# A change to a kernel

A Trainium2 kernel in raw Bass. Each change is traced through the code before it is run; then its result is given, and at the end why.

## The inputs

From the reference program:

~~~python
D_MODEL = 2048
BATCH = 1
SEQ = 256
DEPTH = 1
HEAD_DIM = 128
N_HEAD_SLOTS = 8
DILATED_GROUPS = ((128, 1), (512, 4), (2048, 16))
N_GROUPS = len(DILATED_GROUPS)
ATTN_WIDTH = N_HEAD_SLOTS * HEAD_DIM
POOL_WINDOWS = (2, 4, 8, 16)
N_POOL_GROUPS = len(POOL_WINDOWS)
POOL_WIDTH = D_MODEL // 2
POOL_GROUP = POOL_WIDTH // N_POOL_GROUPS
N_BRANCHES = 2
SPLIT_SIZES = (N_GROUPS * ATTN_WIDTH,
               N_GROUPS * ATTN_WIDTH,
               N_GROUPS * ATTN_WIDTH,
               ATTN_WIDTH,
               POOL_WIDTH,
               POOL_WIDTH,
               N_BRANCHES * D_MODEL)
IN_WIDTH = sum(SPLIT_SIZES)
DEEPNORM_ALPHA = (2.0 * DEPTH) ** 0.25
DEEPNORM_BETA = (8.0 * DEPTH) ** -0.25
LN_EPS = 1e-5
NEG_INF = -1e30
kernel_name = "hybrid_dilated_attn_pool_gated_deepnorm"
_drawn_inputs = setup_inputs
def setup_inputs(seed: int = 0) -> dict:
    key = jax.random.key(seed)
    ks = jax.random.split(key, 11)
    f32 = jnp.float32
    x = jax.random.normal(ks[0], (BATCH, SEQ, D_MODEL), f32)
    w_in = jax.random.normal(ks[1], (DEPTH, D_MODEL, IN_WIDTH), f32) * D_MODEL ** -0.5
    b_gate = jax.random.normal(ks[2], (DEPTH, N_BRANCHES * D_MODEL), f32) * 0.02
    w_pool = jax.random.normal(ks[3], (DEPTH, N_POOL_GROUPS, POOL_GROUP, POOL_GROUP), f32) * POOL_GROUP ** -0.5
    pool_scale = 1.0 + 0.02 * jax.random.normal(ks[4], (DEPTH, POOL_WIDTH), f32)
    w_proj_attn = jax.random.normal(ks[5], (DEPTH, ATTN_WIDTH, D_MODEL), f32) * ATTN_WIDTH ** -0.5 * DEEPNORM_BETA
    w_proj_pool = jax.random.normal(ks[6], (DEPTH, POOL_WIDTH, D_MODEL), f32) * POOL_WIDTH ** -0.5 * DEEPNORM_BETA
    w_out = jax.random.normal(ks[7], (DEPTH, D_MODEL, D_MODEL), f32) * D_MODEL ** -0.5 * DEEPNORM_BETA
    ln_gamma = 1.0 + 0.02 * jax.random.normal(ks[8], (DEPTH, D_MODEL), f32)
    ln_beta = 0.02 * jax.random.normal(ks[9], (DEPTH, D_MODEL), f32)
    return {"x": x, "w_in": w_in, "b_gate": b_gate, "w_pool": w_pool, "pool_scale": pool_scale,
            "w_proj_attn": w_proj_attn, "w_proj_pool": w_proj_pool, "w_out": w_out,
            "ln_gamma": ln_gamma, "ln_beta": ln_beta}
def setup_inputs(seed=0):
    import zlib
    import numpy as np
    out = dict(_drawn_inputs(seed))
    spreads = {}
    factors = {'b_gate': 8.0,
     'pool_scale': 8.0,
     'w_proj_attn': 3.109,
     'ln_gamma': 2.862,
     'ln_beta': 2.783}
    for name, (base, spread) in spreads.items():
        noise = np.random.default_rng([zlib.crc32(name.encode()), seed]).standard_normal(out[name].shape)
        drawn = base * np.exp(spread * noise) if base else spread * noise
        out[name] = __import__('jax').numpy.asarray(drawn.astype(out[name].dtype))
    for name, factor in factors.items():
        out[name] = (out[name] * factor).astype(out[name].dtype)
    return out
~~~

## The kernel

This version passes the check below. Parts that the changes do not touch are left out, as marked.

~~~python
from contextlib import ExitStack
import numpy as np
import concourse.bass as bass
from concourse import mybir
F32 = mybir.dt.float32
F32R = mybir.dt.float32r
ALU = mybir.AluOpType
ACT = mybir.ActivationFunctionType
P = 128
SEQ = 256
D_MODEL = 2048
HEADS = 8
HEAD_DIM = 128
DILATED = ((128, 1), (512, 4), (2048, 16))
GROUPS = len(DILATED)
POOL_WINDOWS = (2, 4, 8, 16)
POOL_GROUP = 256
POOL_WIDTH = D_MODEL // 2
POOL_TILES = POOL_WIDTH // P
POOL_STEPS = 4
POOL_COEFS = POOL_STEPS + 1
LN_EPS = 1e-5
ALPHA = 2.0 ** 0.25
SCALE = HEAD_DIM ** -0.5
NEG_INF = -1e30
TT = SEQ // P
KT = D_MODEL // P
OT = D_MODEL // P
HALF = KT // 2
CHUNK = KT * P
RING = 3
AHEAD = 2
WARM_UP = 8
KEEP_UP = 10
PIECES = tuple((k, k + 2) for k in range(0, KT, 2))
ABREAST = RING
SIDE_BY_SIDE = 6
BY_CHUNK = 3
APART = (ABREAST - 1, ABREAST)
PIECE_COLS = SEQ + ABREAST * P
A_STEPS = HEADS
B_STEPS, B_CHUNKS = 4, 12
QK, V_GROUP, V_CHUNKS, V_TILES = 2 * GROUPS, 4, 4, 6
A_BANKED = QK + 3
def groups_by(h):
    return -(-GROUPS * (h + 1) // V_GROUP)
def has_values(h):
    return groups_by(h) > groups_by(h - 1)
def a_chunks(h):
    return A_BANKED + V_CHUNKS * has_values(h)
def z_attn_at(h):
    return QK + V_CHUNKS if has_values(h) else QK + 2
def u_pool_at(h):
    return z_attn_at(h) + 1 if has_values(h) else QK
def z_pool_at(h):
    return u_pool_at(h) + 1
def turns_at(h):
    return z_attn_at(h) - 1
START = [sum(a_chunks(h) for h in range(before)) for before in range(A_STEPS + 1)]
POOL_MAP = START[A_STEPS]
BANKED = [A_BANKED * h + (j if j < QK else max(j - (a_chunks(h) - A_BANKED), QK))
          for h in range(A_STEPS) for j in range(a_chunks(h))]
def value_runs(group):
    first = group * V_GROUP % V_TILES
    fits = min(V_GROUP, V_TILES - first)
    runs = [(0, first, fits)] + ([(fits, 0, V_GROUP - fits)] if fits < V_GROUP else [])
    return [tuple(P * tile for tile in run) for run in runs]
B_FIRST = POOL_MAP + 1
C_FIRST = B_FIRST + B_STEPS * B_CHUNKS
CHUNKS = C_FIRST + OT
BLOCK = 512
ROWS = 5
BLOCKS = D_MODEL // BLOCK
BLOCK_CHUNKS = OT // BLOCKS
BLOCK_KT = KT // BLOCK_CHUNKS
FROM = 1
SCORES_AFTER, SOFTMAX_SUM = QK, QK + 1
VALUE_PARTS = [TT * sum(len(value_runs(g)) for g in range(before)) for before in range(groups_by(A_STEPS - 1) + 1)]
KEYS = SEQ + (GROUPS - 1) * P
PT_BANKS = 2
PAD = 16
LINE = 512
FIRST_TOGETHER, A_TOGETHER, B_TOGETHER = 2, 1, 1
assert all(dilation % TT == 0 for _, dilation in DILATED[1:])
TOKENS = np.arange(SEQ).reshape(P, TT).T.reshape(-1)
def banked(n, j):
    c = n + j
    return BANKED[c] if c < POOL_MAP else A_STEPS * A_BANKED + c - B_FIRST
def bank_of(n, j):
    c = n + j
    return BANKED[c] % 2 if c < POOL_MAP else c % 2
def banked_per(n):
    return B_CHUNKS
def layer_kernel(nc, first_d, x_d, stream_d, bias_d, scale_d, gamma_d, rows_d, row_kind_d, ident_d, mask_d,
                 coef_d, inv_d, beta_d, out_d):
    with ExitStack() as ctx:
        def sem(name):
            return ctx.enter_context(nc.semaphore(name))
        def psum(name, shape):
            return ctx.enter_context(nc.psum_tensor(name, shape, F32))
        arena = ctx.enter_context(nc.sbuf_tensor("arena", [P, 206 * 256], F32))
        del arena
        base = nc.sbuf_base - 206 * 1024
        base = (base + 31) // 32 * 32
        def place(at, items):
            made = []
            for name, shape, dt in items:
                made.append(nc.alloc_sbuf_tensor_at(name, [P] + shape, dt, offset=at))
                at += 4 * int(np.prod(shape))
            return at, made
# ... lines 111 to 124 left out
        at, (ya,) = place(at_ya, [("ya", [HEADS, 2, SEQ], F32R)])
        at_p = at
        at, (p_hi, p_lo) = place(at_p, [("p_hi", [POOL_TILES, SEQ], F32R),
                                        ("p_lo", [POOL_TILES, SEQ], F32R)])
        at_szp = at + skew
        at, (szp, corr, gate_f, th_gate, gate, mixed_f, sum_f) = place(at_szp, [
            ("szp", [POOL_TILES, SEQ], F32), ("corr", [2, SEQ], F32), ("gate_f", [2, SEQ], F32),
            ("th_gate", [2, SEQ], F32), ("gate", [2, SEQ], F32), ("mixed_f", [SEQ], F32),
            ("sum_f", [SEQ], F32)])
# ... lines 134 to 144 left out
        _, (first_raw,) = place(at_ya + 2048, [("first_raw", [KT * PIECE_COLS], F32)])
        assert at_ya + 2048 + KT * PIECE_COLS * 4 <= at_phase
        _, (zeros,) = place(at_ya, [("zeros", [512], F32R)])
        end_b, (yp, merged) = place(at_phase + (base - at_phase) % LINE, [
            ("yp", [POOL_TILES, 2, SEQ], F32R), ("merged", [OT, 2, SEQ], F32R)])
        _, (yp_f,) = place(end_b - 2 * 2 * SEQ * 4, [("yp_f", [2, 2 * SEQ], F32)])
        _, (res,) = place(at_p, [("res", [TT, D_MODEL], F32)])
        _, (gamma, rows) = place(at_ya, [("gamma", [D_MODEL], F32), ("rows", [D_MODEL], F32)])
        _, (rows_hi, rows_signed) = place(at_phase, [
            ("rows_hi", [D_MODEL], F32), ("rows_signed", [D_MODEL], F32)])
        _, (shift_rows, row_parts) = place(at_szp, [
            ("shift_rows", [TT, P], F32R), ("row_parts", [D_MODEL], F32R)])
        _, (last_hi, last_lo, beta, shifted) = place(base, [
            ("last_hi", [CHUNK], F32R), ("last_lo", [CHUNK], F32R), ("beta", [D_MODEL], F32),
            ("shifted", [2, BLOCK], F32)])
        _, (corr_pair, pair_f) = place(at_szp, [("corr_pair", [2, SEQ], F32), ("pair_f", [2, SEQ], F32)])
# ... lines 161 to 167 left out
        def block_sum(c, t):
            return (value_ps, mixed_ps)[t] if c % 2 == 0 else attn_ps[:, (2 + t) * 512:(3 + t) * 512]
        HALF_BLOCK = BLOCK // 2
        def last_sum(h):
            return attn_ps[:, 3 * 512:3 * 512 + HALF_BLOCK] if h == 0 else mixed_ps[:, 0:HALF_BLOCK]
        def norm_shift(c):
            return attn_ps[:, c * 512:(c + 1) * 512] if c < 2 else proj_ps[:, c - 2, :]
# ... lines 175 to 182 left out
        x_lo_done = sem("x_lo_done")
        hi_split = sem("hi_split")
        lo_split = sem("lo_split")
        chunk_done = sem("chunk_done")
        act_evac = sem("act_evac")
        tanh_done = sem("tanh_done")
        proj_free = sem("proj_free")
        bias_ready = sem("bias_ready")
        qk_split = sem("qk_split")
        scores_ready = sem("scores_ready")
        max_ready = sem("max_ready")
        exp_done = sem("exp_done")
        probs_ready = sem("probs_ready")
        v_hi_done = sem("v_hi_done")
        v_split = sem("v_split")
        pt_ready = sem("pt_ready")
        pt_hi_done = sem("pt_hi_done")
        pt_split = sem("pt_split")
        mixed_ready = sem("mixed_ready")
        mixed_corr_done = sem("mixed_corr_done")
        mixed_free = sem("mixed_free")
        y_split = sem("y_split")
        pool_split = sem("pool_split")
        pool_ready = sem("pool_ready")
        yp_f_ready = sem("yp_f_ready")
        yp_hi_done = sem("yp_hi_done")
        yp_split = sem("yp_split")
        merged_split = sem("merged_split")
        first_rows_done = sem("first_rows_done")
        last_rows_done = sem("last_rows_done")
        rows_added = sem("rows_added")
        rows_split = sem("rows_split")
        row_turned = sem("row_turned")
        shift_rows_ready = sem("shift_rows_ready")
        norm_shift_ready = sem("norm_shift_ready")
        vec = sem("vec")
        var_ready = sem("var_ready")
        std_ready = sem("std_ready")
        shift_ready = sem("shift_ready")
        out_ready = sem("out_ready")
        out_landed = sem("out_landed")
        N_CONSTS = 6
        CONSTS = 16 * N_CONSTS
        block = ctx.enter_context(nc.Block())
        def piece_cols(q):
            return slice(PIECES[q][0] * P, PIECES[q][1] * P)
        def piece_raw(q):
            return first_raw[:, PIECES[q][0] * PIECE_COLS:PIECES[q][1] * PIECE_COLS]
        def piece_x(q):
            before, upto = PIECES[q]
            return piece_raw(q)[:, 0:(upto - before) * SEQ].rearrange("p (k s) -> p k s", s=SEQ)
        def piece_w(q):
            before, upto = PIECES[q]
            return piece_raw(q)[:, (upto - before) * SEQ:(upto - before) * PIECE_COLS].rearrange(
                "p (n c) -> p n c", n=ABREAST)
        def parts_of(q):
            return [slice(n, n + 1) for n in range(ABREAST)] if q < BY_CHUNK else [slice(0, ABREAST)]
        def x_parts_of(q):
            before, upto = PIECES[q]
            return [slice(k, k + 1) for k in range(before, upto)] if q == 0 else [slice(before, upto)]
        def x_parts_done(k):
            q = k // (PIECES[0][1] - PIECES[0][0])
            return k + 1 if q == 0 else PIECES[0][1] + q
        def parts_done(n, q):
            return q * ABREAST + n + 1 if q < BY_CHUNK else BY_CHUNK * (ABREAST - 1) + q + 1
        def apart(j):
            return attn_ps[:, (j - APART[0]) * 512:(j - APART[0] + 1) * 512]
        def landed(eng, n, j, i, per):
            eng.wait_ge(raw_landed[(n + j) % RING], 16 * ((n + j) // RING) + i * (16 * per // RING))
        @block.sync
        def _(sp):
            def load(slot, chunk):
                sp.dma_start(w_raw[:, slot, :], stream_d[chunk, :, :]).then_inc(raw_landed[slot], 16)
            for q, (before, upto) in enumerate(PIECES):
                lies = slice(P * before * PIECE_COLS, P * upto * PIECE_COLS)
                sp.dma_start(piece_raw(q), first_d[lies].rearrange("(p c) -> p c", p=P)).then_inc(piece_landed[q], 16)
            for slot in range(RING):
                load(slot, RING + slot)
            for dst, src in ((mask[:, :, :], mask_d), (ident[:, :], ident_d), (coef[:, :], coef_d),
                             (gate_bias[:, :], bias_d), (pool_scale[:, :], scale_d), (inv[:, :, :], inv_d)):
                sp.dma_start(dst, src).then_inc(consts_landed, 16)
            whole = (CHUNKS - RING) // RING
            with sp.Fori(1, whole) as i:
                for j in range(RING):
                    sp.wait_ge(lo_split, i * (2 * RING) + 2 * (j + 1))
                    sp.dma_start(w_raw[:, j, :],
                                 stream_d[bass.ds(i * RING + (RING + j), 1), :, :]
                                 .rearrange("a p n -> (a p) n")).then_inc(raw_landed[j], 16)
            for n in range(RING * (whole + 1), CHUNKS):
                sp.wait_ge(lo_split, 2 * (n - RING + 1))
                load(n % RING, n)
            for n in range(TT * BLOCKS):
                sp.wait_ge(out_ready, n + 1)
                t, cols = n // BLOCKS, slice(n % BLOCKS * BLOCK, (n % BLOCKS + 1) * BLOCK)
                sp.dma_start(out_d[t, :, cols], res[:, t, cols]).then_inc(out_landed, 16)
            sp.wait_ge(out_landed, 16 * TT * BLOCKS)
        @block.tensor
        def _(pe):
            mm, turn = nc.tensor.matmul, nc.tensor.transpose
            def product(out, a_hi, a_lo, b_hi, b_lo, first=True, last=True):
                mm(out, a_hi, b_hi, start=first, stop=False)
                mm(out, a_hi, b_lo, start=False, stop=False)
                return mm(out, a_lo, b_hi, start=False, stop=last)
            def k_tiles(slot, ks, moving, lo_count=None):
                for k in ks:
                    bank, tile, first, last = moving(k)
                    mm(bank, w_hi[:, slot, k * P:(k + 1) * P], tile.rearrange("p a s -> p (a s)"),
                       start=first, stop=False)
                if lo_count is not None:
                    pe.wait_ge(lo_split, lo_count)
                for k in ks:
                    bank, tile, first, last = moving(k)
                    done = mm(bank[:, SEQ:2 * SEQ], w_lo[:, slot, k * P:(k + 1) * P], tile[:, 0, :],
                              start=False, stop=last)
                return done
            def chunk(n, j, i, per, moving, together=A_TOGETHER, between=None):
                slot = (n + j) % RING
                for half in range(2):
                    count = 2 * (n + j) + half + 1 + i * (2 * per)
                    pe.wait_ge(hi_split if together > 1 else lo_split, count)
                    for k in range(half * HALF, (half + 1) * HALF, together):
                        lo_first = together > 1 and k == half * HALF
                        done = k_tiles(slot, range(k, k + together), moving, count if lo_first else None)
                    if half == 0 and between is not None:
                        between()
                done.then_inc(chunk_done, 1)
            def next_bank(n, j, i):
                pe.wait_ge(proj_free, FROM + banked(n, j) + i * banked_per(n))
            def from_x(bank):
                return lambda k: (proj_ps[:, bank, :], xt[:, k, :, :], k == 0, k == KT - 1)
            def first_bank(n):
                return apart(n) if n in APART else proj_ps[:, n, :]
            def first_part(n, q):
                bank, ks = first_bank(n), range(*PIECES[q])
                pe.wait_ge(piece_hi_done, parts_done(n, q))
                for k in ks:
                    pe.wait_ge(x_lo_done, x_parts_done(k))
                    mm(bank, w_hi[:, n, k * P:(k + 1) * P], xt[:, k, :, :].rearrange("p a s -> p (a s)"),
                       start=(k == 0), stop=False)
                pe.wait_ge(piece_lo_done, parts_done(n, q))
                for k in ks:
                    done = mm(bank[:, SEQ:2 * SEQ], w_lo[:, n, k * P:(k + 1) * P], xt[:, k, 0, :],
                              start=False, stop=(k == KT - 1))
                return done
            def first_chunks():
                for q in range(SIDE_BY_SIDE):
                    for n in range(ABREAST):
                        first_part(n, q)
                for n in range(ABREAST):
                    for q in range(SIDE_BY_SIDE, len(PIECES)):
                        done = first_part(n, q)
                    done.then_inc(chunk_done, 1)
# ... lines 335 to 441 left out
            def from_y(k):
                bank, kk = k // HALF, k % HALF
                return (attn_ps[:, bank * 512:(bank + 1) * 512], (ya, yp)[bank][:, kk, :, :],
                        kk == 0, kk == HALF - 1)
# ... lines 446 to 456 left out
            def out_weights(n, part):
                return (last_hi, last_lo)[part][:, :] if n == CHUNKS - 1 else (w_hi, w_lo)[part][:, n % RING, :]
            def out_products(n, kk, t):
                c, k = (n - C_FIRST) // BLOCK_CHUNKS, (n - C_FIRST) % BLOCK_CHUNKS * BLOCK_KT + kk
                cols, tokens = slice(kk * BLOCK, (kk + 1) * BLOCK), slice(t * P, (t + 1) * P)
                if k == 0 and c >= 2:
                    pe.wait_ge(rows_added, TT * (c - 2) + t + 1)
                return product(block_sum(c, t)[:, :], merged[:, k, 0, tokens], merged[:, k, 1, tokens],
                               out_weights(n, 0)[:, cols], out_weights(n, 1)[:, cols], k == 0, k == KT - 1)
# ... lines 466 to 481 left out
            for h in range(2):
                pe.wait_ge(rows_added, (TT + 2, TT * 3)[h])
                for k in range(KT):
                    n, kk = CHUNKS - BLOCK_CHUNKS + k // BLOCK_KT, k % BLOCK_KT
# ... lines 486 to 491 left out
            pe.wait_ge(shift_ready, 1)
            turn(value_ps[0:ROWS, 0:P], shift_parts[:, 1, 0:ROWS], ident[:, :]).then_inc(row_turned, 1)
            pe.wait_ge(rows_split, 1)
            pe.wait_ge(shift_rows_ready, 1)
# ... lines 496 to 499 left out
        def _(act):
            activation = nc.scalar.activation
            def hi_part(slot, half):
                cols = slice(half * HALF * P, (half + 1) * HALF * P)
                activation(w_hi[:, slot, cols], w_raw[:, slot, cols], ACT.Copy).then_inc(hi_split, 1)
            def split_hi(n, j, i, per):
                landed(act, n, j, i, per)
                if n or j >= RING or per:
                    act.wait_ge(chunk_done, FROM + n + j - AHEAD + i * per)
                for half in range(2):
                    hi_part((n + j) % RING, half)
            def correction(n, j, i, per, pair=False, own_bank=False):
                act.wait_ge(chunk_done, FROM + n + j + 1 + i * per)
                if pair:
                    act.wait_ge(proj_free, FROM + banked(n, j) - 2 + i * banked_per(n))
                    activation(corr_pair[:, :, :], proj_pair[:, :, SEQ:2 * SEQ], ACT.Copy).then_inc(act_evac, 1)
                else:
                    b = bank_of(n, j)
                    source = (apart(n + j) if own_bank else proj_ps[:, b, :])[:, SEQ:2 * SEQ]
                    activation(corr[:, b, :], source, ACT.Copy).then_inc(act_evac, 1)
                act.wait_ge(proj_free, FROM + banked(n, j) + i * banked_per(n))
            for q, (before, upto) in enumerate(PIECES):
                act.wait_ge(piece_landed[q], 16)
                for k in x_parts_of(q):
                    activation(xt[:, k, 0, :], piece_x(q)[:, k.start - before:k.stop - before, :],
                               ACT.Copy).then_inc(x_hi_done, 1)
                for n in parts_of(q):
                    activation(w_hi[:, n, piece_cols(q)], piece_w(q)[:, n, :], ACT.Copy).then_inc(piece_hi_done, 1)
            act.sem_inc(hi_split, 2 * ABREAST)
            def exp_probs(i):
                act.wait_ge(max_ready, i + 1)
                for t in range(TT):
                    activation(s_sb[:, t, :], s_sb[:, t, :], ACT.Exp, bias=nmax[:, t:t + 1], scale=SCALE,
                               accum_out=den[:, t:t + 1]).then_inc(exp_done, 1)
            def v_hi_parts(i):
                act.wait_ge(chunk_done, FROM + START[i] + z_attn_at(i))
                for t in range(TT):
                    for source, dst, width in value_runs(groups_by(i) - 1):
                        activation(v_hi[:, t, dst:dst + width], v_ps[t][:, source:source + width],
                                   ACT.Copy).then_inc(v_hi_done, 1)
            def pt_hi_parts(i):
                for b in range(PT_BANKS):
                    act.wait_ge(pt_ready, i * PT_BANKS + b + 1)
                    activation(pt[:, b, 0, :], attn_ps[:, b * 512:(b + 1) * 512],
                               ACT.Copy).then_inc(pt_hi_done, 1)
            def head(i, first):
                for j in range(a_chunks(i)):
# ... lines 547 to 557 left out
                    if j in (z_attn_at(i), z_pool_at(i)):
                        act.wait_ge(proj_free, FROM + banked(n, 0) + 1)
                        z = int(j == z_pool_at(i))
                        activation(th_gate[:, z, :], gate_f[:, z, :], ACT.Tanh, scale=0.5).then_inc(tanh_done, 1)
            def mix_correction(i):
                act.wait_ge(mixed_ready, i + 1)
                activation(mixed_corr[:, :], mixed_ps[:, SEQ:2 * SEQ], ACT.Copy).then_inc(mixed_corr_done, 1)
            for i in range(A_STEPS - 1):
                head(i, i == 0)
                mix_correction(i)
            head(A_STEPS - 1, False)
            split_hi(POOL_MAP, AHEAD, 0, 0)
            act.wait_ge(chunk_done, FROM + POOL_MAP + 1)
            act.dma_start(res[:, :, :], x_d).then_inc(tail_landed, 16)
            mix_correction(A_STEPS - 1)
            for g in range(POOL_TILES // 2):
                act.wait_ge(yp_f_ready, g + 1)
                activation(yp[:, 2 * g:2 * g + 2, 0, :],
                           yp_f[:, g % 2, :].rearrange("p (m s) -> p m s", m=2), ACT.Copy).then_inc(yp_hi_done, 1)
            act.wait_ge(bias_ready, 1)
            with act.Fori(0, B_STEPS) as i:
                for j in range(B_CHUNKS):
                    split_hi(B_FIRST, j + AHEAD, i, B_CHUNKS)
                    correction(B_FIRST, j, i, B_CHUNKS, pair=j % 3 == 2)
                    if j % 3 < 2:
                        act.wait_ge(proj_free, FROM + banked(B_FIRST, j) + 1 + i * B_CHUNKS)
                        activation(th_gate[:, j % 3, :], gate_f[:, j % 3, :], ACT.Tanh,
                                   bias=half_bias[:, bass.ds(i * 4 + ((j % 3) * OT + j // 3), 1)],
                                   scale=0.5).then_inc(tanh_done, 1)
            act.wait_ge(chunk_done, FROM + C_FIRST)
            act.dma_start(gamma[:, :], gamma_d).then_inc(tail_landed, 16)
            act.dma_start(beta[:, :], beta_d).then_inc(tail_landed, 16)
            act.dma_start(rows[0:ROWS, :], rows_d).then_inc(tail_landed, 16)
            act.dma_start(row_kind[0:ROWS, 0:2], row_kind_d).then_inc(tail_landed, 16)
            whole = (OT - AHEAD) // RING
            with act.Fori(0, whole) as i:
                for j in range(RING):
                    split_hi(C_FIRST, j + AHEAD, i, RING)
            for e in range(whole * RING + AHEAD, OT - 1):
                split_hi(C_FIRST, e, 0, 0)
            landed(act, CHUNKS - 1, 0, 0, 0)
            for half in range(2):
                cols = slice(half * HALF * P, (half + 1) * HALF * P)
                activation(last_hi[:, cols], w_raw[:, (CHUNKS - 1) % RING, cols], ACT.Copy).then_inc(hi_split, 1)
            activation(rstd[:, 4:5], ident[:, 0:1], ACT.Sqrt)
            for t in range(TT):
                act.wait_ge(var_ready, t + 1)
                activation(rstd[:, t:t + 1], mv[:, t, 2:3], ACT.Sqrt).then_inc(std_ready, 1)
            act.wait_ge(row_turned, 1)
            activation(shift_rows[0:ROWS, 1, :], value_ps[0:ROWS, 0:P], ACT.Copy).then_inc(shift_rows_ready, 1)
        @block.vector
        def _(dve):
            tt, ts = nc.vector.tensor_tensor, nc.vector.tensor_scalar
            stt, copy = nc.vector.scalar_tensor_tensor, nc.vector.tensor_copy
            class Chain:
                count, per, i = 0, 0, 0
                def ready(self):
                    dve.wait_ge(vec, self.count + (self.i * self.per if self.per else 0))
                def add(self, ins):
                    ins.then_inc(vec, 1)
                    self.count += 1
                def link(self, ins):
                    self.add(ins)
                    self.ready()
            chain = Chain()
            for counted in (proj_free, pt_split, v_split, mixed_free):
                dve.sem_inc(counted, FROM)
            def lo_part(slot, half):
                cols = slice(half * HALF * P, (half + 1) * HALF * P)
                tt(w_lo[:, slot, cols], w_raw[:, slot, cols], w_hi[:, slot, cols].bitcast(F32),
                   ALU.subtract).then_inc(lo_split, 1)
            def split_lo(n, j, i, per):
                slot = (n + j) % RING
                for half in range(2):
                    dve.wait_ge(hi_split, 2 * (n + j) + half + 1 + i * (2 * per))
                    lo_part(slot, half)
            def halves_summed(dst, n, j, i, own_bank=False):
                dve.wait_ge(act_evac, banked(n, j) + 1 + i * banked_per(n))
                source = (apart(n + j) if own_bank else proj_ps[:, bank_of(n, j), :])[:, 0:SEQ]
                tt(dst, source, corr[:, bank_of(n, j), :], ALU.add).then_inc(proj_free, 1)
            def freed(n, j, i):
                dve.wait_ge(proj_free, FROM + banked(n, j) + 1 + i * banked_per(n))
            nc.vector.memset(zeros[:, :].bitcast(F32), 0.0).then_inc(zeros_ready, 1)
            for q, (before, upto) in enumerate(PIECES):
                for k in x_parts_of(q):
                    dve.wait_ge(x_hi_done, x_parts_done(k.stop - 1))
                    tt(xt[:, k, 1, :], piece_x(q)[:, k.start - before:k.stop - before, :],
                       xt[:, k, 0, :].bitcast(F32), ALU.subtract).then_inc(x_lo_done, 1)
                for n in parts_of(q):
                    dve.wait_ge(piece_hi_done, parts_done(n.stop - 1, q))
                    tt(w_lo[:, n, piece_cols(q)], piece_w(q)[:, n, :],
                       w_hi[:, n, piece_cols(q)].bitcast(F32), ALU.subtract).then_inc(piece_lo_done, 1)
            dve.sem_inc(lo_split, 2 * ABREAST)
            for pad in (u_pad, pool_a, pool_b):
                chain.add(nc.vector.memset(pad[:, 0:PAD], 0.0))
            chain.ready()
            def sigmoid(z, count, i, per):
                dve.wait_ge(tanh_done, count + i * per)
                chain.link(ts(gate[:, z, :], th_gate[:, z, :], 0.5, 0.5, ALU.mult, ALU.add))
            def masked_max(i):
                dve.wait_ge(scores_ready, i + 1)
                dve.wait_ge(consts_landed, CONSTS)
                chain.add(tt(s_sb[:, :, SEQ:KEYS],
                             attn_ps[:, 0:1024].rearrange("p (t c) -> p t c", t=TT)[:, :, SEQ:2 * SEQ],
                             mask[:, :, SEQ:KEYS], ALU.add))
                for t in range(TT):
                    chain.add(nc.vector.tensor_tensor_reduce(
                        s_sb[:, t, 0:SEQ], attn_ps[:, 1024 + t * SEQ:1024 + (t + 1) * SEQ], mask[:, t, 0:SEQ], 1.0,
                        -3.0e38, ALU.add, ALU.max, smax[:, t:t + 1]))
                chain.ready()
                chain.add(nc.vector.memset(smax[:, 4:6], 0.0))
                for t in range(TT):
                    chain.add(nc.vector.tensor_tensor_reduce(
                        s_sb[:, t, SEQ:KEYS], attn_ps[:, t * 512:t * 512 + SEQ], s_sb[:, t, SEQ:KEYS], 1.0,
                        -3.0e38, ALU.add, ALU.max, smax[:, TT + t:TT + t + 1]))
                chain.ready()
                chain.link(tt(smax[:, 0:TT], smax[:, 0:TT], smax[:, TT:2 * TT], ALU.max))
                ts(nmax[:, 0:2], smax[:, 0:2], -SCALE, None, ALU.mult).then_inc(max_ready, 1)
            def normalise(i):
                dve.wait_ge(exp_done, i * 2 + 2)
                chain.link(nc.vector.reciprocal(rden[:, 0:2], den[:, 0:2]))
                for t in range(TT):
                    ts(s_sb[:, t, :], s_sb[:, t, :], rden[:, t:t + 1], None, ALU.mult).then_inc(probs_ready, 1)
            def pool(h):
                src = u_pad
                for k, dst in enumerate((pool_a, pool_b, pool_a, pool_b)):
                    back = PAD - 2 ** k
                    chain.link(stt(out=dst[:, PAD:PAD + SEQ], in0=src[:, back:back + SEQ],
                                   scalar=coef[:, bass.ds(h * POOL_COEFS + k, 1)],
                                   in1=src[:, PAD:PAD + SEQ], op0=ALU.mult, op1=ALU.add))
                    src = dst
                chain.link(tt(pool_a[:, PAD:2 * PAD], src[:, PAD:2 * PAD], tile_of(inv, h), ALU.mult))
                chain.add(tt(sum_f[:, 0:PAD], pool_a[:, PAD:2 * PAD], u_pad[:, PAD:2 * PAD], ALU.subtract))
                chain.link(stt(out=sum_f[:, PAD:SEQ], in0=src[:, 2 * PAD:PAD + SEQ],
                               scalar=coef[:, bass.ds(h * POOL_COEFS + POOL_STEPS, 1)],
                               in1=u_pad[:, 2 * PAD:PAD + SEQ], op0=ALU.mult, op1=ALU.subtract))
                hi, lo = (tile_of(part, h).rearrange("p (a n) -> p a n", a=TT) for part in (p_hi, p_lo))
                chain.link(copy(hi, in_halves(sum_f[:, :])))
                tt(lo, in_halves(sum_f[:, :]), hi.bitcast(F32), ALU.subtract).then_inc(pool_split, 1)
            def in_halves(row):
                return row.rearrange("p (n a) -> p a n", a=TT)
            def tile_of(t, tile):
                return t[:, bass.ds(tile, 1), :].rearrange("p a s -> p (a s)")
            def split(src, parts, tile, signal):
                both = parts[:, bass.ds(tile, 1), :, :].rearrange("p a b s -> p (a b) s")
                chain.link(copy(both[:, 0, :], src))
                tt(both[:, 1, :], src, both[:, 0, :].bitcast(F32), ALU.subtract).then_inc(signal, 1)
            def pt_lo_parts(i):
                for b in range(PT_BANKS):
                    dve.wait_ge(pt_hi_done, i * PT_BANKS + b + 1)
                    tt(pt[:, b, 1, :], attn_ps[:, b * 512:(b + 1) * 512],
                       pt[:, b, 0, :].bitcast(F32), ALU.subtract).then_inc(pt_split, 1)
            def v_lo_parts(i):
                group = groups_by(i) - 1
                runs = value_runs(group)
                for t in range(TT):
                    dve.wait_ge(v_hi_done, VALUE_PARTS[group] + (t + 1) * len(runs))
                    for source, dst, width in runs:
                        tt(v_lo[:, t, dst:dst + width], v_ps[t][:, source:source + width],
                           v_hi[:, t, dst:dst + width].bitcast(F32), ALU.subtract).then_inc(v_split, 1)
            def head(i, first):
                z_attn, u_pool, z_pool = z_attn_at(i), u_pool_at(i), z_pool_at(i)
                for j in range(a_chunks(i)):
# ... lines 721 to 738 left out
                    if j == z_attn:
                        halves_summed(gate_f[:, 0, :], n, 0, 0)
                        sigmoid(0, 1 + (z_attn > z_pool), i, 2)
                        chain.add(tt(silu_za[:, :], gate_f[:, 0, :], gate[:, 0, :], ALU.mult))
                    if j == SCORES_AFTER:
                        masked_max(i)
                    if j == z_attn - 1 and has_values(i):
                        v_lo_parts(i)
                    if j == u_pool:
                        dve.wait_ge(act_evac, banked(n, 0) + 1)
                        main, rest = (row.rearrange("p (a n) -> p a n", a=TT)
                                      for row in (proj_ps[:, bank_of(n, 0), 0:SEQ], corr[:, bank_of(n, 0), :]))
                        tt(in_halves(u_pad[:, PAD:PAD + SEQ]), main, rest, ALU.add).then_inc(proj_free, 1)
                    if j == z_pool:
                        halves_summed(gate_f[:, 1, :], n, 0, 0)
                        sigmoid(1, 1 + (z_pool > z_attn), i, 2)
                        chain.add(stt(out=tile_of(szp, i), in0=gate_f[:, 1, :],
                                      scalar=pool_scale[:, bass.ds(i, 1)], in1=gate[:, 1, :],
                                      op0=ALU.mult, op1=ALU.mult))
            def gated_mix(i):
                dve.wait_ge(mixed_corr_done, i + 1)
                tt(mixed_f[:, :], mixed_ps[:, 0:SEQ], mixed_corr[:, :], ALU.add).then_inc(mixed_free, 1)
                dve.wait_ge(mixed_free, FROM + i + 1)
                chain.link(tt(mixed_f[:, :], mixed_f[:, :], silu_za[:, :], ALU.mult))
                split(mixed_f[:, :], ya, i, y_split)
            for i in range(A_STEPS - 1):
# ... lines 765 to 767 left out
            split_lo(POOL_MAP, AHEAD, 0, 0)
            ts(half_bias[:, :], gate_bias[:, :], 0.5, None, ALU.mult).then_inc(bias_ready, 1)
            gated_mix(A_STEPS - 1)
            chain.per = 0
            for g in range(POOL_TILES // 2):
# ... lines 773 to 776 left out
                if g >= 2:
                    dve.wait_ge(yp_split, g - 1)
                tt(yp_f[:, g % 2, :], attn_ps[:, g * 512:(g + 1) * 512],
                   szp[:, 2 * g:2 * g + 2, :].rearrange("p a s -> p (a s)"), ALU.mult).then_inc(yp_f_ready, 1)
                if g % 2 == 1:
                    for b in (g - 1, g):
                        dve.wait_ge(yp_hi_done, b + 1)
                        tt(yp[:, 2 * b:2 * b + 2, 1, :], yp_f[:, b % 2, :].rearrange("p (m s) -> p m s", m=2),
                           yp[:, 2 * b:2 * b + 2, 0, :].bitcast(F32), ALU.subtract).then_inc(yp_split, 1)
            per_b = 4 * 5
            start_b = chain.count
            with dve.Fori(0, B_STEPS) as i:
                chain.i, chain.per = i, per_b
                for j in range(B_CHUNKS):
                    split_lo(B_FIRST, j + AHEAD, i, B_CHUNKS)
                    tanhs = 2 * A_STEPS + j // 3 * 2
                    if j % 3 < 2:
                        if j % 3 == 1:
                            sigmoid(0, tanhs + 1, i, 2 * B_STEPS)
                        halves_summed(gate_f[:, j % 3, :], B_FIRST, j, i)
                    else:
                        sigmoid(1, tanhs + 2, i, 2 * B_STEPS)
                        dve.wait_ge(act_evac, banked(B_FIRST, j) + 1 + i * B_CHUNKS)
                        tt(pair_f[:, :, :], proj_pair[:, :, 0:SEQ], corr_pair[:, :, :],
                           ALU.add).then_inc(proj_free, 1)
                        freed(B_FIRST, j, i)
                        chain.link(tt(pair_f[:, :, :], pair_f[:, :, :], gate[:, :, :], ALU.mult))
                        chain.link(tt(sum_f[:, :], pair_f[:, 0, :], pair_f[:, 1, :], ALU.add))
                        split(sum_f[:, :], merged, i * 4 + j // 3, merged_split)
            assert chain.count - start_b == per_b, chain.count - start_b
            chain.count, chain.per = start_b + per_b * B_STEPS, 0
            def add_rows(c, t):
                at = res[:, t, c * BLOCK:(c + 1) * BLOCK]
                stt(out=at, in0=at, scalar=ALPHA, in1=block_sum(c, t)[:, :],
                    op0=ALU.mult, op1=ALU.add).then_inc(rows_added, 1)
            def statistics(c, t):
                dve.wait_ge(rows_added, TT * c + t + 1)
                chain.add(nc.vector.bn_stats(stats[:, t, c, :], res[:, t, c * BLOCK:(c + 1) * BLOCK]))
            def times_gamma(c, t):
                at = res[:, t, c * BLOCK:(c + 1) * BLOCK]
                chain.add(tt(at, at, gamma[:, c * BLOCK:(c + 1) * BLOCK], ALU.mult))
            def last_half(h):
                cols = slice((BLOCKS - 1) * BLOCK + h * HALF_BLOCK, (BLOCKS - 1) * BLOCK + (h + 1) * HALF_BLOCK)
                at = res[:, 1, cols]
                dve.wait_ge(last_rows_done, h + 1)
                stt(out=at, in0=at, scalar=ALPHA, in1=last_sum(h), op0=ALU.mult, op1=ALU.add).then_inc(rows_added, 1)
                dve.wait_ge(rows_added, TT * (BLOCKS - 1) + 1 + h + 1)
                chain.add(nc.vector.bn_stats(stats[:, 1, BLOCKS - 1 + h, :], at))
                if h == 1:
                    variance(1)
                chain.ready()
                chain.add(tt(at, at, gamma[:, cols], ALU.mult))
            def variance(t):
                chain.ready()
                chain.link(nc.vector.bn_aggr(mv[:, t, 0:2], stats[:, t, 0:BLOCKS + t, :].rearrange("p a s -> p (a s)")))
                ts(mv[:, t, 2:3], mv[:, t, 1:2], LN_EPS, None, ALU.add).then_inc(var_ready, 1)
            def token_rstd(t):
                dve.wait_ge(std_ready, t + 1)
                chain.add(nc.vector.reciprocal(rstd[:, 2 + t:3 + t], rstd[:, t:t + 1]))
            def token_shift(t, parts):
                chain.ready()
                for out in (shift[:, t:t + 1], shift_parts[:, t, 0:1].bitcast(F32R),
                            shift_parts[:, t, 1:2].bitcast(F32R))[0:3 if parts else 1]:
                    chain.add(stt(out=out, in0=mv[:, t, 0:1], scalar=-1.0, in1=rstd[:, 2 + t:3 + t],
                                  op0=ALU.mult, op1=ALU.mult))
                chain.ready()
            def normalise_here(t, c):
                cols = slice(c * BLOCK, (c + 1) * BLOCK)
                at = res[:, t, cols]
                chain.link(stt(out=shifted[:, c % 2, :], in0=gamma[:, cols], scalar=shift[:, t:t + 1],
                               in1=beta[:, cols], op0=ALU.mult, op1=ALU.add))
                stt(out=at, in0=at, scalar=rstd[:, 2 + t:3 + t], in1=shifted[:, c % 2, :],
                    op0=ALU.mult, op1=ALU.add).then_inc(out_ready, 1)
            def normalise_rows(t, c):
                dve.wait_ge(norm_shift_ready, c)
                at = res[:, t, c * BLOCK:(c + 1) * BLOCK]
                stt(out=at, in0=at, scalar=rstd[:, 2 + t:3 + t], in1=norm_shift(c)[:, :],
                    op0=ALU.mult, op1=ALU.add).then_inc(out_ready, 1)
            def split_rows():
                chain.link(copy(rows_hi[0:ROWS, :].bitcast(F32R), rows[0:ROWS, :]))
                chain.link(ts(rows_signed[0:ROWS, :], rows_hi[0:ROWS, :], row_kind[0:ROWS, 1:2], None, ALU.mult))
                stt(out=row_parts[0:ROWS, :], in0=rows[0:ROWS, :], scalar=row_kind[0:ROWS, 0:1],
                    in1=rows_signed[0:ROWS, :], op0=ALU.mult, op1=ALU.add).then_inc(rows_split, 1)
            chain.link(nc.vector.memset(shift_parts[:, :, :], 1.0))
            for e in range(OT - 1):
                if e + AHEAD < OT - 1:
                    split_lo(C_FIRST, e + AHEAD, 0, 0)
                if e + AHEAD == OT - 1:
                    for half in range(2):
                        cols = slice(half * HALF * P, (half + 1) * HALF * P)
                        dve.wait_ge(hi_split, 2 * (CHUNKS - 1) + half + 1)
                        tt(last_lo[:, cols], w_raw[:, (CHUNKS - 1) % RING, cols], last_hi[:, cols].bitcast(F32),
                           ALU.subtract).then_inc(lo_split, 1)
                if e % BLOCK_CHUNKS == BLOCK_CHUNKS - 1:
                    c = e // BLOCK_CHUNKS
                    dve.wait_ge(chunk_done, FROM + C_FIRST + e + 1)
                    dve.wait_ge(tail_landed, 16 * 5)
                    for t in range(TT):
                        add_rows(c, t)
                    for t in range(TT):
                        statistics(c, t)
                    chain.ready()
                    for t in range(TT):
                        times_gamma(c, t)
                    if c == 0:
                        split_rows()
            c = BLOCKS - 1
            dve.wait_ge(first_rows_done, 1)
            add_rows(c, 0)
            statistics(c, 0)
            variance(0)
            times_gamma(c, 0)
            token_rstd(0)
            token_shift(0, False)
            for b in range(BLOCKS):
                normalise_here(0, b)
            last_half(0)
            last_half(1)
            token_rstd(1)
            token_shift(1, True)
            tt(shift_parts[:, 1, 2:3].bitcast(F32R), shift[:, 1:2], shift_parts[:, 1, 0:1],
               ALU.subtract).then_inc(shift_ready, 1)
            normalise_here(1, 0)
            for b in range(1, BLOCKS):
                normalise_rows(1, b)
def _mask():
    t, s = TOKENS[:, None], TOKENS[None, :]
    rows = []
    for tile in range(TT):
        own = slice(tile * P, (tile + 1) * P)
        parts = []
        for g, (window, dilation) in enumerate(DILATED):
            sees = (s <= t) & (t - s <= window) & ((t - s) % dilation == 0)
            m = np.where(sees, 0.0, NEG_INF).astype(np.float32)
            parts.append(m[own] if g == 0 else m[own, own])
        rows.append(np.concatenate(parts, axis=1))
    return np.ascontiguousarray(np.stack(rows, axis=1))
def _pool_tables():
    coef = np.zeros((POOL_TILES, POOL_COEFS), np.float32)
    inv = np.zeros((POOL_TILES, PAD), np.float32)
    for tile in range(POOL_TILES):
        w = POOL_WINDOWS[tile * P // POOL_GROUP]
        coef[tile, :int(np.log2(w))] = 1.0
        coef[tile, POOL_STEPS] = 1.0 / w
        inv[tile] = 1.0 / np.minimum(np.arange(1, PAD + 1), w).astype(np.float32)
    return (np.ascontiguousarray(np.broadcast_to(coef.reshape(1, -1), (P, POOL_TILES * POOL_COEFS))),
            np.ascontiguousarray(np.broadcast_to(inv.reshape(1, POOL_TILES, PAD), (P, POOL_TILES, PAD))))
def _tiles(w):
    k, n = w.shape
    return w.reshape(k // P, P, n // P, P).transpose(2, 1, 0, 3)
def _stream(w_in, w_pool, w_proj_attn, w_proj_pool, w_out):
    cols = _tiles(w_in)
    qkv = GROUPS * HEADS
    z_attn, u_pool, z_pool = 3 * qkv, 3 * qkv + HEADS, 3 * qkv + HEADS + POOL_TILES
    gates = z_pool + POOL_TILES
    stream = np.empty((CHUNKS, P, CHUNK), np.float32)
    n = 0
    for h in range(HEADS):
        order = [part * qkv + g * HEADS + h for g in range(GROUPS) for part in range(2)]
        order += [None] * (a_chunks(h) - len(order))
        order[z_attn_at(h)], order[u_pool_at(h)], order[z_pool_at(h)] = z_attn + h, u_pool + h, z_pool + h
        for j, tile in enumerate(order):
            if tile is not None:
                stream[n + j] = cols[tile].reshape(P, CHUNK)
        if has_values(h):
# ... lines 942 to 947 left out
    n += 1
    attn, pool = _tiles(w_proj_attn), _tiles(w_proj_pool)
    last = w_out.reshape(BLOCK_CHUNKS, BLOCK_KT, P, BLOCKS, BLOCK).transpose(3, 0, 2, 1, 4)
    for d in range(OT):
        stream[n] = cols[gates + d].reshape(P, CHUNK)
        stream[n + 1] = cols[gates + OT + d].reshape(P, CHUNK)
        stream[n + 2] = np.concatenate([attn[d], pool[d]], axis=1).reshape(P, CHUNK)
        n += 3
    stream[n:] = last.reshape(OT, P, CHUNK)
    return stream
def _first(xt, stream):
    parts = [xt.transpose(1, 0, 2)] + [stream[n].reshape(P, KT, P) for n in range(ABREAST)]
    return np.concatenate([np.concatenate([part[:, before:upto].reshape(P, -1) for part in parts], axis=1).reshape(-1)
                           for before, upto in PIECES])
def kernel(x, w_in, b_gate, w_pool, pool_scale, w_proj_attn, w_proj_pool, w_out, ln_gamma, ln_beta):
# ... lines 963 to 970 left out
    arrays = {
        "first": _first(x.T.reshape(KT, P, SEQ), stream),
        "x_rows": x.reshape(TT, P, D_MODEL).transpose(1, 0, 2),
        "weights": stream,
        "gate_bias": b_gate.reshape(2 * OT, P).T,
        "pool_scale": pool_scale.reshape(POOL_TILES, P).T,
        "gamma_row": ln_gamma.reshape(1, D_MODEL).repeat(P, axis=0),
        "rows": np.stack([ln_gamma, ln_gamma, ln_gamma, ln_beta, ln_beta]),
        "row_kind": np.array([(0, 1), (1, -1), (0, 1), (0, 1), (1, -1)], np.float32),
# ... lines 980 to 982 left out
        "pool_inv": inv,
        "beta_row": ln_beta.reshape(1, D_MODEL).repeat(P, axis=0),
    }
    arrays = {f"in_{k}": np.ascontiguousarray(v) for k, v in arrays.items()}
    nc = bacc.Bacc("TRN2", target_bir_lowering=False, num_devices=1)
    args = [nc.dram_tensor(k, v.shape, mybir.dt.from_np(v.dtype), kind="ExternalInput").ap()
            for k, v in arrays.items()]
    args.append(nc.dram_tensor("out_rows", (TT, P, D_MODEL), F32, kind="ExternalOutput").ap())
# ... lines 991 to 996 left out
~~~

## The check

Each version is built for the chip and then run in the instruction-level simulator with its race detector on. The run must end, and the outputs must be finite and agree with the reference within bounds. A version can fail by a data race, a semaphore race, a deadlock, NaN or inf, wrong values, a read of memory that it has not written, or a refusal by the build. The simulator fills memory that was never written with NaN and refuses most reads of bytes that still belong to an earlier tile.

## Change 1, to the kernel above

~~~diff
--- before.py
+++ after.py
@@ -218,6 +218,9 @@
         vec = sem("vec")
         var_ready = sem("var_ready")
         std_ready = sem("std_ready")
+        eps_ready = sem("eps_ready")
+        half_counted = sem("half_counted")
+        half_scaled = sem("half_scaled")
         shift_ready = sem("shift_ready")
         out_ready = sem("out_ready")
         out_landed = sem("out_landed")
@@ -600,11 +603,18 @@
                 cols = slice(half * HALF * P, (half + 1) * HALF * P)
                 activation(last_hi[:, cols], w_raw[:, (CHUNKS - 1) % RING, cols], ACT.Copy).then_inc(hi_split, 1)
             activation(rstd[:, 4:5], ident[:, 0:1], ACT.Sqrt)
+            act.wait_ge(eps_ready, 1)
             for t in range(TT):
                 act.wait_ge(var_ready, t + 1)
-                activation(rstd[:, t:t + 1], mv[:, t, 2:3], ACT.Sqrt).then_inc(std_ready, 1)
+                activation(rstd[:, t:t + 1], mv[:, t, 1:2], ACT.Sqrt, bias=rstd[:, 5:6]).then_inc(std_ready, 1)
             act.wait_ge(row_turned, 1)
             activation(shift_rows[0:ROWS, 1, :], value_ps[0:ROWS, 0:P], ACT.Copy).then_inc(shift_rows_ready, 1)
+        @block.gpsimd
+        def _(pool):
+            cols = slice(D_MODEL - HALF_BLOCK, D_MODEL)
+            pool.wait_ge(half_counted, 1)
+            nc.gpsimd.tensor_tensor(res[:, 1, cols], res[:, 1, cols], gamma[:, cols],
+                                    ALU.mult).then_inc(half_scaled, 1)
         @block.vector
         def _(dve):
             tt, ts = nc.vector.tensor_tensor, nc.vector.tensor_scalar
@@ -821,15 +831,19 @@
                 dve.wait_ge(last_rows_done, h + 1)
                 stt(out=at, in0=at, scalar=ALPHA, in1=last_sum(h), op0=ALU.mult, op1=ALU.add).then_inc(rows_added, 1)
                 dve.wait_ge(rows_added, TT * (BLOCKS - 1) + 1 + h + 1)
-                chain.add(nc.vector.bn_stats(stats[:, 1, BLOCKS - 1 + h, :], at))
-                if h == 1:
+                counted = nc.vector.bn_stats(stats[:, 1, BLOCKS - 1 + h, :], at)
+                if h == 0:
+                    chain.add(counted)
+                    chain.ready()
+                    chain.add(tt(at, at, gamma[:, cols], ALU.mult))
+                else:
+                    counted.then_inc(half_counted, 1)
+                    dve.wait_ge(half_counted, 1)
                     variance(1)
-                chain.ready()
-                chain.add(tt(at, at, gamma[:, cols], ALU.mult))
             def variance(t):
                 chain.ready()
-                chain.link(nc.vector.bn_aggr(mv[:, t, 0:2], stats[:, t, 0:BLOCKS + t, :].rearrange("p a s -> p (a s)")))
-                ts(mv[:, t, 2:3], mv[:, t, 1:2], LN_EPS, None, ALU.add).then_inc(var_ready, 1)
+                nc.vector.bn_aggr(mv[:, t, 0:2],
+                                  stats[:, t, 0:BLOCKS + t, :].rearrange("p a s -> p (a s)")).then_inc(var_ready, 1)
             def token_rstd(t):
                 dve.wait_ge(std_ready, t + 1)
                 chain.add(nc.vector.reciprocal(rstd[:, 2 + t:3 + t], rstd[:, t:t + 1]))
@@ -857,6 +871,7 @@
                 chain.link(ts(rows_signed[0:ROWS, :], rows_hi[0:ROWS, :], row_kind[0:ROWS, 1:2], None, ALU.mult))
                 stt(out=row_parts[0:ROWS, :], in0=rows[0:ROWS, :], scalar=row_kind[0:ROWS, 0:1],
                     in1=rows_signed[0:ROWS, :], op0=ALU.mult, op1=ALU.add).then_inc(rows_split, 1)
+            nc.vector.memset(rstd[:, 5:6], LN_EPS).then_inc(eps_ready, 1)
             chain.link(nc.vector.memset(shift_parts[:, :, :], 1.0))
             for e in range(OT - 1):
                 if e + AHEAD < OT - 1:
@@ -898,6 +913,8 @@
                ALU.subtract).then_inc(shift_ready, 1)
             normalise_here(1, 0)
             for b in range(1, BLOCKS):
+                if b == BLOCKS - 1:
+                    dve.wait_ge(half_scaled, 1)
                 normalise_rows(1, b)
 def _mask():
     t, s = TOKENS[:, None], TOKENS[None, :]
~~~

### Trace

1. The diff, hunk by hunk.
 - Semaphores `eps_ready`, `half_counted` and `half_scaled` are added.
 - ScalarE waits on `eps_ready`. Its Sqrt now reads `mv[:, t, 1:2]` with `bias=rstd[:, 5:6]`, where it used to read `mv[:, t, 2:3]`.
 - A gpsimd program is new. It waits `half_counted >= 1`, multiplies `res[:, 1, cols]` by `gamma[:, cols]` in place, and increments `half_scaled`.
 - `last_half`: for h=0 the multiply stays on VectorE. For h=1 `bn_stats` increments `half_counted` instead of `vec`, VectorE waits on it, `variance(1)` runs, and the VectorE multiply is gone.
 - `variance`: `bn_aggr` now increments `var_ready` itself, and the `LN_EPS` add is gone.
 - VectorE fills `rstd[:, 5:6]` with `LN_EPS` just before the `shift_parts` memset.
 - VectorE waits `half_scaled >= 1` before `normalise_rows(1, 3)`.

2. Semaphores. Each new one has exactly one increment and waits only for 1, so no two increments can satisfy the same wait. `half_counted` has two waiters (VectorE and gpsimd) and nothing clears it. The printed part declares some fifty semaphores, under the 256 on the core, of which some are reserved.

3. Does the bias column hold eps before ScalarE reads it? The writer is `nc.vector.memset(rstd[:, 5:6], LN_EPS).then_inc(eps_ready, 1)`. The reader comes after `act.wait_ge(eps_ready, 1)`, so the increment on the memset's completion covers the read. Other printed writers of `rstd` are column 4 (the dummy Sqrt), columns 0 and 1 (Sqrt outputs) and columns 2 and 3 (reciprocals). None touches column 5.

4. Is `rstd` six columns wide, and is its place free at the memset? Its placement is in lines left out. The passing code shows use up to column 4 only. The width and any aliasing with earlier small buffers cannot be settled from the printed lines. The memset comes after the B loop, immediately before the existing `shift_parts` memset. This remains an unseen line, not a finding.

5. Operands of the Sqrt. ACTIVATE computes func(scale*in + bias), and the Trainium skill's ScalarE page allows bias as a per-partition [128,1] pointer. With scale left at its default of 1, the result is sqrt(var + 1e-5), equal to the old path up to rounding. Source, bias and output are all SBUF fp32. `mv[:, t, 1:2]` is the variance, the same column the old `ts` read. No printed line still reads `mv[:, t, 2:3]`.

6. The removed link after `bn_aggr`. `token_shift` reads `mv[:, t, 0:1]` on VectorE, and VectorE issue order does not protect a same-engine read after write. For t=0: `bn_aggr` completes and raises `var_ready` to 1. ScalarE waits for 1, runs Sqrt and raises `std_ready` to 1. `token_rstd(0)` then does `dve.wait_ge(std_ready, 1)` before the reciprocal and before `token_shift(0, False)`. The chain is complete. For t=1 the values are 2 and 2. `bn_aggr` of t=1 writes `mv[:, 1, 0:2]`, disjoint from anything ScalarE reads for t=0.

7. What follows `variance(0)`: `times_gamma(3, 0)` rewrites `res[:, 0, 1536:2048]`. Its earlier reader, `bn_stats`, is in the chain, and `variance` opens with `chain.ready()`. The writer `add_rows(3, 0)` was waited for through `rows_added >= 7`. The dropped link covered only `mv`, so nothing for `res` went with it.

8. `last_half(0)`: columns 1536:1792 of token tile 1. The `stt` raises `rows_added` to 8, the wait is 2*3+1+0+1 = 8, `bn_stats` writes `stats[:, 1, 3, :]` in the chain, `chain.ready()` passes, and the multiply joins the chain. This matches the old order for h=0.

9. `last_half(1)`: columns 1792:2048. The wait is `rows_added >= 9`, `bn_stats` writes `stats[:, 1, 4, :]` and raises `half_counted` to 1, and VectorE waits for it. `variance(1)` first does `chain.ready()`, which covers `stats[:, 1, 0:4]` and the h=0 multiply. It then reads `stats[:, 1, 0:5, :]`, and the fifth entry is covered by `half_counted`. Every entry has a wait.

10. `vec` arithmetic. Two kinds of increment left the chain: the h=1 `bn_stats` and its multiply, and one link per `variance`. Each went through `add`, so `self.count` falls with the real increments. They all sit after the B loop, where `chain.per` is 0, and `assert chain.count - start_b == per_b` concerns instructions that did not change. The eps memset carries `eps_ready`, so it does not disturb the count.

11. gpsimd inputs. Slice: `D_MODEL - HALF_BLOCK` = 1792 up to 2048, the same as `cols` for h=1. The last write of those bytes is the `stt` with `rows_added` 9, which VectorE waited for before issuing `bn_stats`. `half_counted` rises after `bn_stats` finishes. So the write is ordered before the read on gpsimd, and the `bn_stats` read before the gpsimd write. `gamma` arrives by DMA. VectorE waited `tail_landed >= 16 * 5` at block 0, long before, so gpsimd inherits that order through `half_counted`.

12. gpsimd legality. The operands are fp32 [128, 256] in SBUF with no PSUM operand, and the output coincides element for element with the first input. The GPSIMD page lists `tensor_tensor` as an ordinary operation whose cores work on their own partitions. There is only one such instruction here, so no core-to-core order arises within the printed code. The shared port with VectorE can block one side for a while but changes no value.

13. Concurrent VectorE work while gpsimd runs. `bn_aggr` touches `stats` and `mv`; `token_rstd` and `token_shift` touch small buffers. `normalise_here(1, 0)` writes `res[:, 1, 0:512]` and reads `gamma[:, 0:512]`. `normalise_rows(1, 1)` and `(1, 2)` write columns 512:1536. None meets 1792:2048, and two reads of `gamma` do not conflict.

14. Last trip, b=3: `dve.wait_ge(half_scaled, 1)` stands before the `stt` on columns 1536:2048. The right half is scaled by gpsimd. The left half's multiply was waited for in `variance(1)`. Is a multiply lost or doubled? Each half is multiplied once. The output DMA n=7 waits `out_ready >= 8`, set by this `stt`, so it follows gpsimd's write too.

15. Deadlock? `eps_ready` depends only on VectorE leaving the B loop, and ScalarE takes that wait after its last hi split. VectorE's C-phase needs those hi splits, which precede the wait. gpsimd needs only `half_counted`, and VectorE waits for gpsimd only at the end. Sqrt for t=1 needs `var_ready` 2, raised before `dve.wait_ge(std_ready, 2)`. No cycle forms.

16. PE and `value_ps`. `shift_ready` and `row_turned` are unchanged. The old wait on the h=1 multiply protected only `res`, which neither the turn nor the shift product reads in the printed lines.

17. Weighing. No printed line shows an unordered access, a wrong count or an illegal operand. The riskiest new access is the gpsimd in-place multiply, closed before its use by `dve.wait_ge(half_scaled, 1)`. The residual doubt is the unseen width and placement of `rstd`, whose column 5 is new. The forecast is a pass.

Verdict before the run: it passes the check (chance of passing: 87 in 100).

### Result

The version passed the check.

## Why change 1 passed

A near version failed with a data race:

~~~text
RaceCondition: Single-core race (core 0)
WRITE(res_98) without proper synchronization with prior op READ(res_98) which is DVE instruction #993, but this WRITE is only synchronized with DVE instructions through #992.
Prior Instruction I-7604 : DVE BNStats wait:S[rows_added]>=9 out=[dt.float32@stats_62_set+72:[[96, 128], [1, 6]]] in=[dt.float32@res_98_set+3840:[[4096, 128], [1, 256]]]  update:S[vec]++1
Current Instruction I-5880 :  PL TensorTensor wait:S[rows_added]>=9 out=[dt.float32@res_98_set+3840:[[4096, 128], [1, 256]]] in=[dt.float32@res_98_set+3840:[[4096, 128], [1, 256]], dt.float32@gamma_99_set+1792:[[2048, 128], [1, 256]]] op=AluOpType.mult  update:S[half_scaled]++1
~~~

From that version to this one (the hunks that bear on the fault; 5 others are left out):

~~~diff
--- before.py
+++ after.py
@@ -604,5 +613,5 @@
         def _(pool):
             cols = slice(D_MODEL - HALF_BLOCK, D_MODEL)
-            pool.wait_ge(rows_added, TT * BLOCKS + 1)
+            pool.wait_ge(half_counted, 1)
             nc.gpsimd.tensor_tensor(res[:, 1, cols], res[:, 1, cols], gamma[:, cols],
                                     ALU.mult).then_inc(half_scaled, 1)
@@ -823,14 +832,20 @@
                 stt(out=at, in0=at, scalar=ALPHA, in1=last_sum(h), op0=ALU.mult, op1=ALU.add).then_inc(rows_added, 1)
                 dve.wait_ge(rows_added, TT * (BLOCKS - 1) + 1 + h + 1)
-                chain.add(nc.vector.bn_stats(stats[:, 1, BLOCKS - 1 + h, :], at))
+                counted = nc.vector.bn_stats(stats[:, 1, BLOCKS - 1 + h, :], at)
                 if h == 0:
+                    chain.add(counted)
                     chain.ready()
                     chain.add(tt(at, at, gamma[:, cols], ALU.mult))
                 else:
+                    counted.then_inc(half_counted, 1)
+                    dve.wait_ge(half_counted, 1)
                     variance(1)
             def variance(t):
                 chain.ready()
-                chain.link(nc.vector.bn_aggr(mv[:, t, 0:2], stats[:, t, 0:BLOCKS + t, :].rearrange("p a s -> p (a s)")))
-                chain.add(ts(rstd[:, 2 + t:3 + t], mv[:, t, 1:2], LN_EPS, -0.5, ALU.add, ALU.mult))
+                nc.vector.bn_aggr(mv[:, t, 0:2],
+                                  stats[:, t, 0:BLOCKS + t, :].rearrange("p a s -> p (a s)")).then_inc(var_ready, 1)
+            def token_rstd(t):
+                dve.wait_ge(std_ready, t + 1)
+                chain.add(nc.vector.reciprocal(rstd[:, 2 + t:3 + t], rstd[:, t:t + 1]))
             def token_shift(t, parts):
                 chain.ready()
~~~

The easiest place to break is the in-place multiply that moved to gpsimd. It overwrites `res[:, 1, 1792:2048]`, the elements that the h=1 `bn_stats` on VectorE reads. This version gives that `bn_stats` `counted.then_inc(half_counted, 1)` and makes gpsimd do `pool.wait_ge(half_counted, 1)`. The write therefore starts after the read has completed, and also after the `stt` that produced the data.

The near version waited `pool.wait_ge(rows_added, TT * BLOCKS + 1)`, which is 9. The `stt` raises that count before `bn_stats` runs, while `bn_stats` updated only `vec`, on which gpsimd did not wait. The message names this pair: DVE BNStats #993 reading `res_98_set+3840` (2048 + 1792), and the PL TensorTensor writing there, both waiting `S[rows_added]>=9`, with gpsimd ordered only through #992.

The deciding rule, from the message, is that a write on another engine needs a wait that covers the earlier reader, not just the producer. The skill's overview agrees that engines synchronize only through semaphores. In the kernel before the change the multiply was on VectorE behind `chain.ready()`, which covered that `bn_stats`. At the far end `dve.wait_ge(half_scaled, 1)` orders the multiply before `normalise_rows(1, 3)`.

The trace in hindsight. Step 11 decided it: it names both hazards on the half, the producer's write and the `bn_stats` read, and closes them with `half_counted`. Step 14 closes the other side.

One count is false. Step 2 says "The printed part declares some fifty semaphores"; the printed `sem(...)` lines number 41 before the change and 44 after it. The conclusion that they fit stands.

Recounted and right: waits 7, 8 and 9 on `rows_added`, five `stats` entries, `out_ready >= 8`. Step 4 rested on left-out lines for the width and placement of `rstd`; the pass settles in the simulator that column 5 is usable. It leaves the timing on a chip not run.

To carry over. When an in-place update moves to another engine, check that its wait covers the last reader of the old bytes, not only their producer, and that later readers wait for the update.
